# A change to a kernel

A Trainium2 kernel in raw Bass. Each change is traced through the code before it is run; then its result is given, and at the end why.

## The inputs

From the reference program:

~~~python
D_MODEL = 2048
BATCH = 1
SEQ = 256
DEPTH = 2
N_MIXERS = 2
N_HEADS = 8
HEAD_DIM = 128
V_DIM = 2 * HEAD_DIM
ATTN_WIDTH = N_HEADS * V_DIM
DIFF_QKV_COLS = 2 * N_HEADS * HEAD_DIM * 2 + N_HEADS * V_DIM
SW_GROUPS = ((128, 1), (512, 4), (2048, 16))
N_SW_GROUPS = len(SW_GROUPS)
SW_STEPS = 128
SW_GROUP_COLS = 2 * N_HEADS * HEAD_DIM + N_HEADS * V_DIM
BLOCK = 128
NUM_BUCKETS = 32
MAX_DISTANCE = 2048
D_FF = 5632
CONV_WIDTH = 3
EPS = 1e-6
NEG = -1e30
N_DIFF_LAYERS = (DEPTH + 1) // 2
N_DIL_LAYERS = DEPTH // 2
kernel_name = "hybrid_diffattn_dilated_convffn"
_drawn_inputs = setup_inputs
def setup_inputs(seed: int = 0) -> dict:
    key = jax.random.key(seed)
    ks = jax.random.split(key, 20)
    f32 = jnp.float32
    nrm = lambda k, shape, s: jax.random.normal(k, shape, f32) * s
    gain = lambda k, shape: 1.0 + 0.02 * jax.random.normal(k, shape, f32)
    return {
        "x": jax.random.normal(ks[0], (BATCH, SEQ, D_MODEL), f32),
        "rel_bias": nrm(ks[1], (NUM_BUCKETS, N_HEADS), 0.2),
        "ln_mix": gain(ks[2], (DEPTH, D_MODEL)),
        "ln_ffn": gain(ks[3], (DEPTH, D_MODEL)),
        "a_w_qkv": nrm(ks[4], (N_DIFF_LAYERS, D_MODEL, DIFF_QKV_COLS), D_MODEL ** -0.5),
        "a_q_norm": gain(ks[5], (N_DIFF_LAYERS, HEAD_DIM)),
        "a_k_norm": gain(ks[6], (N_DIFF_LAYERS, HEAD_DIM)),
        "a_lambda": nrm(ks[7], (N_DIFF_LAYERS, 4, HEAD_DIM), 0.1),
        "a_subln": gain(ks[8], (N_DIFF_LAYERS, V_DIM)),
        "a_w_o": nrm(ks[9], (N_DIFF_LAYERS, ATTN_WIDTH, D_MODEL), ATTN_WIDTH ** -0.5),
        "b_w_qkv": nrm(ks[10], (N_DIL_LAYERS, D_MODEL, N_SW_GROUPS * SW_GROUP_COLS), D_MODEL ** -0.5),
        "b_q_norm": gain(ks[11], (N_DIL_LAYERS, N_SW_GROUPS, HEAD_DIM)),
        "b_k_norm": gain(ks[12], (N_DIL_LAYERS, N_SW_GROUPS, HEAD_DIM)),
        "b_w_o": nrm(ks[13], (N_DIL_LAYERS, ATTN_WIDTH, D_MODEL), ATTN_WIDTH ** -0.5),
        "f_w_up": nrm(ks[14], (DEPTH, D_MODEL, 2 * D_FF), D_MODEL ** -0.5),
        "f_conv_w": nrm(ks[15], (DEPTH, CONV_WIDTH, 2 * D_FF), CONV_WIDTH ** -0.5),
        "f_conv_b": nrm(ks[16], (DEPTH, 2 * D_FF), 0.02),
        "f_w_down": nrm(ks[17], (DEPTH, D_FF, D_MODEL), D_FF ** -0.5),
    }
def setup_inputs(seed=0):
    import zlib
    import numpy as np
    out = dict(_drawn_inputs(seed))
    spreads = {}
    factors = {'ln_ffn': 3.289,
     'a_q_norm': 3.63,
     'a_k_norm': 4.001,
     'a_subln': 3.91,
     'b_q_norm': 23.109,
     'b_k_norm': 25.391,
     'f_conv_b': 3.319}
    for name, (base, spread) in spreads.items():
        noise = np.random.default_rng([zlib.crc32(name.encode()), seed]).standard_normal(out[name].shape)
        drawn = base * np.exp(spread * noise) if base else spread * noise
        out[name] = jnp.asarray(drawn.astype(out[name].dtype))
    for name, factor in factors.items():
        out[name] = (out[name] * factor).astype(out[name].dtype)
    return out
~~~

## The kernel

This version passes the check below. Parts that the changes do not touch are left out, as marked.

~~~python
import math
from contextlib import ExitStack, contextmanager
import numpy as np
import concourse.bass as bass
from concourse import mybir
F32 = mybir.dt.float32
F32R = mybir.dt.float32r
I32 = mybir.dt.int32
ALU = mybir.AluOpType
ACT = mybir.ActivationFunctionType
AX = mybir.AxisListType
P = 128
SEQ, D = 256, 2048
M = SEQ // P
KB = D // P
H, HD, VD = 8, 128, 256
F = 5632
FB = F // P
EPS = 1e-6
SCALE = HD ** -0.5
BUCKETS, MAX_DISTANCE = 32, 2048
GROUPS = ((128, 1), (512, 4), (2048, 16))
G = len(GROUPS)
MASKED = -1e30
LAM_INIT = 0.8 - 0.6 * math.exp(-0.3 * 0)
W = 2048
SLOTS = 4
LEAD = 2
# ... lines 29 to 35 stand in the diff
UP0 = (AO0 + OUT, 0)
DN0 = (UP0[0] + UP * UP_BLOCKS, 0)
B0 = DN0[0] + DOWN
BO0 = B0 + H * B_HEAD
UP0 = (UP0[0], BO0 + OUT)
DN0 = (DN0[0], UP0[1] + UP * UP_BLOCKS)
END = DN0[1] + DOWN
assert all(x % SLOTS == 0 for x in (A_HEAD, 2 * B_HEAD, 2 * UP, DOWN))
def up_entry(c):
    for first, end in zip(UP0, DN0):
        if first <= c < end:
            return (c - first) % UP
    return None
def kind(c):
    e = up_entry(c)
    return "std" if e is None else ENTRIES[e][0]
def by_dma(c):
    return up_entry(c) in BY_DMA
def loads_of(c):
    if A0 <= c < AO0:
        return 2 if (c - A0) % A_HEAD < 4 else 1
    if B0 <= c < BO0:
        return 3
    if up_entry(c) is not None:
        return 0 if kind(c) == "sum" else 2
    return 1
def landed(c):
    return 16 * sum(loads_of(i) for i in range(c % SLOTS, c + 1, SLOTS))
def lows(c):
    return sum(not by_dma(i) for i in range(c + 1))
def dma_lows(c):
    return sum(by_dma(i) for i in range(c + 1))
def sums(c):
    return sum(kind(i) == "sum" for i in range(c + 1))
TURN = 2 * UP
TURN_LOWS, TURN_DMA, TURN_SUMS = lows(UP0[0] + TURN) - lows(UP0[0]), 2 * len(BY_DMA), 2 * len(FAST)
def turn_loads(c):
    return landed(c + TURN) - landed(c) if c + TURN < DN0[0 if c < DN0[0] else 1] else 0
A_RATE, B_RATE, RATE = 16 * 3 // A_HEAD, 16 * 9 // B_HEAD, 16 // SLOTS
G_MIX, G_FFN, G_AQ, G_AK, G_BQ, G_BK, G_SUB = 0, 32, 64, 65, 66, 69, 72
GAINS = 74
ROW = 384
KINDS = 1 + G
A_STEPS = (0, 2, 3, 6)
A_LAST_STEPS = (0, 2, 3, 5)
B_STEPS = (2, 4, 6, 8)
B_LAST_STEPS = (1, 2, 4, 5)
MAGIC = 0x5F3759DF
NEWTON = 3
RSQRT_STEPS = 3 + 3 * NEWTON
def bucket_of(dist):
    exact = BUCKETS // 2
    n = max(dist, 0)
    if n < exact:
        return n
    return min(exact + int(math.log(n / exact) / math.log(MAX_DISTANCE / exact) * (BUCKETS - exact)), BUCKETS - 1)
def shape_tables():
    onehot = np.zeros((BUCKETS, ROW), np.float32)
    for i in range(ROW):
        onehot[bucket_of(SEQ - 1 - i), i] = 1.0
    dist = P + np.arange(P)[:, None] - np.arange(SEQ)[None, :]
    masks = np.zeros((P, KINDS, SEQ), np.float32)
    masks[:, 0][dist < 0] = MASKED
    for g, (_, dil) in enumerate(GROUPS):
        masks[:, 1 + g][(dist < 0) | (dist % dil != 0) | (dist > P * dil)] = MASKED
    return {"identity": np.eye(P, dtype=np.float32), "onehot": onehot, "masks": masks}
class Chain:
    def __init__(self, engine, sem):
        self.engine, self.sem, self.n, self.offset = engine, sem, 0, 0
    def step(self, instruction):
        instruction.then_inc(self.sem, 1)
        self.n += 1
    def settle(self):
        self.engine.wait_ge(self.sem, self.n + self.offset)
    @contextmanager
    def loop(self, turn, turns, steps):
        start, self.offset = self.n, turn * steps
        yield
        assert self.n - start == steps, (self.n - start, steps)
        self.n, self.offset = start + steps * turns, 0
def trunk(nc, x, rel_bias, ln_mix, ln_ffn, a_w_qkv, a_q_norm, a_k_norm, a_lambda, a_subln, a_w_o,
          b_w_qkv, b_q_norm, b_k_norm, b_w_o, f_w_up, f_conv_w, f_conv_b, f_w_down,
          identity, onehot, masks, out):
    bias_rows = nc.dram_tensor("bias_rows", (H, ROW), F32)
    bias_wide = nc.dram_tensor("bias_wide", (P, H, ROW), F32)
    with ExitStack() as ctx:
        def sb(name, shape, dt=F32):
            return ctx.enter_context(nc.sbuf_tensor(name, shape, dt))
        def sem(name):
            return ctx.enter_context(nc.semaphore(name))
        w_raw = sb("w_raw", [P, SLOTS, W])
        w_hi = sb("w_hi", [P, SLOTS, W], F32R)
        w_lo = sb("w_lo", [P, SLOTS, W], F32R)
        xT = sb("xT", [P, KB, 2, SEQ], F32R)
        mixT = sb("mixT", [P, 4, len(FAST), 2, P], F32R)
        resid = sb("resid", [P, M, D])
        ident = sb("ident", [P, P])
        gains = sb("gains", [P, GAINS])
        conv = sb("conv", [P, 2, 4, 2 * FB])
        sub_g = sb("sub_g", [P, 2])
        nlam = sb("nlam", [P, 1])
        small = sb("small", [P, 96])
        psum = ctx.enter_context(nc.psum_tensor("psum", [P, 8, 512], F32))
        phase = sb("phase", [P, 14848])
        def part(at, *dims):
            n = int(np.prod(dims))
            assert at + n <= 14848
            v = phase[:, at:at + n]
            if len(dims) == 2:
                v = v.rearrange("p (a b) -> p a b", b=dims[1])
            if len(dims) == 3:
                v = v.rearrange("p (a b c) -> p a b c", b=dims[1], c=dims[2])
            return v
        squared = part(0, M, D)
        a_qk = part(0, M, 512)
        a_sq = part(1024, M, 512)
        a_qT = part(2048, 2, SEQ)
        a_kT = part(2560, 2, SEQ)
        a_v = part(3072, M, VD)
        a_lg = part(3584, 768)
        a_a = part(4352, 384)
        a_aT = part(4736, 3, P)
        a_o = part(5120, M, VD)
        a_oT = part(5632, KB, SEQ)
        a_bias = part(9728, H, SEQ)
        b_raw = part(0, G * M, 512)
        b_qT = part(3072, G, SEQ)
        b_kT = part(3840, G, SEQ)
        b_v = part(4608, G * M, VD)
        b_lg = part(6144, 1152)
        b_pT = part(7296, 9, P)
        b_sq = part(7296, G * M, 256)
        b_bias = part(8960, G, SEQ)
        b_mask = part(9728, G, SEQ)
        b_row = part(10496, SEQ)
        b_oT = part(10752, KB, SEQ)
        hT = part(0, FB, SEQ)
        u = part(11264, 2 * M, 512)
        x_f32 = part(11264, 2 * len(FAST), SEQ)
        mix_f32 = part(12288, 4, len(FAST), P)
        c_gate = part(13312, 4, SEQ)
        t_onehot = part(5632, ROW)
        t_mask = part(6016, 1, SEQ)
        t_rows = part(6272, ROW)
        t_rel = part(6656, H)
        t_lam = part(11776, 4, HD)
        t_gain = part(12288, P)
        t_conv = part(12416, 8, P)
        t_prod = part(13440, 2, HD)
        ssp = small[:, 0:8]
        r_ss, r_r, r_t = small[:, 8:10], small[:, 10:12], small[:, 12:14]
        n_ss, n_r, n_t = small[:, 16:28], small[:, 28:40], small[:, 40:52]
        mx, nmx = small[:, 52:56], small[:, 56:60]
        den, rden, rneg = small[:, 60:64], small[:, 64:68], small[:, 68:70]
        o_ss, o_r = n_ss[:, 8:10], n_r[:, 8:10]
        lam_s, lam_e = small[:, 76:78], small[:, 78:80]
        x_in = [sem(f"x_in{q}") for q in range(4)]
        (
            ident_in, onehot_in, mask_in, rel_in, lam_in, gain_in, small_gain_in, conv_in
        ) = (sem(n) for n in (
            "ident_in", "onehot_in", "mask_in", "rel_in", "lam_in", "gain_in", "small_gain_in",
            "conv_in"))
        (
            pe_setup, bias_rows_made, bias_rows_out, bias_wide_out, a_row_in, a_bias_ready, b_mask_in,
            gains_ready, lam_prod, lam_exp, lam_ready, consts_ready
        ) = (sem(n) for n in (
            "pe_setup", "bias_rows_made", "bias_rows_out", "bias_wide_out", "a_row_in", "a_bias_ready",
            "b_mask_in", "gains_ready", "lam_prod", "lam_exp", "lam_ready", "consts_ready"))
        w_in = [sem(f"w_in{s}") for s in range(SLOTS)]
        hi_ready, lo_ready, used = sem("w_hi_ready"), sem("w_lo_ready"), sem("w_used")
        sum_ready, lo_negated, lo_added = sem("w_sum_ready"), sem("w_lo_negated"), sem("w_lo_added")
        mix_ready, mix_hi, mix_lo = sem("mix_ready"), sem("mix_hi"), sem("mix_lo")
        p1_out, combined, u_summed = sem("p1_out"), sem("combined"), sem("u_summed")
        dve_chain = sem("dve_chain")
        r_add, r_sq, r_rstd = (sem(n) for n in ("r_add", "r_sq", "r_rstd"))
        xT_ps, xT_hi, xT_lo = sem("xT_ps"), sem("xT_hi"), sem("xT_lo")
        xs_hi, xs_lo = sem("xs_hi"), sem("xs_lo")
        (a_qk_act, a_qk_dve, a_sq_ready, a_qkn, a_tqk, a_qT_ready, a_kT_ready, a_v_act, a_v_dve, a_scores,
         a_lg_ready, a_nmx, a_probs, a_diff, a_ta, a_aT_ready, a_pv, a_rstd, a_on, a_to, a_oT_act,
         a_oT_dve) = (sem(n) for n in (
             "a_qk_act", "a_qk_dve", "a_sq_ready", "a_qkn", "a_tqk", "a_qT_ready", "a_kT_ready", "a_v_act", "a_v_dve",
             "a_scores", "a_lg_ready", "a_nmx", "a_probs", "a_diff", "a_ta", "a_aT_ready", "a_pv", "a_rstd",
             "a_on", "a_to", "a_oT_act", "a_oT_dve"))
        (b_raw_act, b_raw_dve, b_sq_ready, b_qkn, b_vheld, b_tqk, b_qT_ready, b_kT_ready, b_scores, b_row_in, b_bias_ready,
         b_lg_ready, b_nmx, b_exp, b_rden, b_probs, b_tp, b_pT_act, b_pT_dve, b_pv, b_oT_act,
         b_oT_dve) = (sem(n) for n in (
             "b_raw_act", "b_raw_dve", "b_sq_ready", "b_qkn", "b_vheld", "b_tqk", "b_qT_ready", "b_kT_ready",
             "b_scores", "b_row_in", "b_bias_ready", "b_lg_ready", "b_nmx", "b_exp", "b_rden", "b_probs", "b_tp",
             "b_pT_act", "b_pT_dve", "b_pv", "b_oT_act", "b_oT_dve"))
        (gate_u, val_u, gate_t, val_t, gate_init, val_init, gate_taps, val_taps, silu_ready, h_ready) = (
            sem(n) for n in ("gate_u", "val_u", "gate_t", "val_t", "gate_init", "val_init", "gate_taps", "val_taps",
                             "silu_ready", "h_ready"))
        down_quarter = sem("down_quarter")
        out_done = sem("out_done")
        block = ctx.enter_context(nc.Block())
        def at_least(engine, s, value):
            if not (isinstance(value, int) and value <= 0):
                engine.wait_ge(s, value)
        def xT_bank(n, k):
            if n == 0:
                return 4 + k // 2 % 4
            return k // 2 if n == 1 else k // 2 ^ 4
        def is_turn(turn, n):
            return isinstance(turn, int) and turn == n
        def b_bank(g, odd):
            return 4 + 2 * ((g + odd) % 2)
        def up_bank(layer, odd, tile=0):
            return 4 * ((odd + layer) % 2) + 2 * tile
        def down_bank(layer, q):
            return (2 * q + 4 * (1 - layer)) % 8
        def out_bank(n, half):
            return 4 * half if n == 1 else 4 - 4 * half
        def block_of(prev, b):
            return bass.ds(prev * 4 + b, 1)
        def tiles_of(ring, slot):
            return ring[:, slot, :].rearrange("p (i c) -> p i c", i=4)
        def raw_read(engine, c, turn=0):
            if by_dma(c):
                engine.wait_ge(lo_added, 16 * dma_lows(c) + turn * (16 * TURN_DMA))
            else:
                at_least(engine, lo_ready, lows(c) + turn * TURN_LOWS)
        def lo_made(engine, c, turn=0):
            raw_read(engine, c, turn)
        def chunk_used(engine, c, more=0):
            engine.wait_ge(used, c + 1 + more)
        @block.sync
        def _(sp):
            def load_x(q):
                cols = slice(512 * q, 512 * (q + 1))
                src = x[0].rearrange("(m p) d -> p m d", p=P)[:, :, cols]
                sp.dma_start(resid[:, :, cols], src).then_inc(x_in[q], 16)
            def free_slot(c, more=0):
                at_least(sp, lo_ready, lows(c - SLOTS) + more)
            def load_a_head(c, h, more=0):
                for j in range(A_HEAD):
                    if isinstance(h, int) and j < 4:
                        load_x(j)
                    free_slot(c + j, more)
                    rows = a_w_qkv[0, 512 * (j % 4):512 * (j % 4 + 1), :]
                    slot = (c + j) % SLOTS
                    if j < 4:
                        tile = w_raw[:, slot, :].rearrange("p (k c) -> p k c", k=4)
                        for s in range(2):
                            src = rows[:, 2048 * s:2048 * (s + 1)].rearrange("(k p) c -> p k c", p=P)
                            sp.dma_start(tile[:, :, 256 * s:256 * (s + 1)],
                                         src[:, :, bass.ts(h, 256)]).then_inc(w_in[slot], 16)
                    else:
                        src = rows[:, 4096:6144].rearrange("(k p) c -> p k c", p=P)[:, :, bass.ts(h, 256)]
                        dst = w_raw[:, slot, 0:1024].rearrange("p (k c) -> p k c", k=4)
                        sp.dma_start(dst, src).then_inc(w_in[slot], 16)
            def load_b_head(c, h, more=0):
                for j in range(B_HEAD):
                    g, slot = j // 4, (c + j) % SLOTS
                    free_slot(c + j, more)
                    rows = b_w_qkv[0, 512 * (j % 4):512 * (j % 4 + 1), 4096 * g:4096 * (g + 1)]
                    dst = w_raw[:, slot, :].rearrange("p (k c) -> p k c", k=4)
                    for at, n, first in ((0, HD, 0), (HD, HD, 1024), (256, VD, 2048)):
                        src = rows[:, first:first + H * n].rearrange("(k p) c -> p k c", p=P)[:, :, bass.ts(h, n)]
                        sp.dma_start(dst[:, :, at:at + n], src).then_inc(w_in[slot], 16)
            def load_out(c, w):
                for j in range(OUT):
                    slot = (c + j) % SLOTS
                    free_slot(c + j)
                    src = w[0, 256 * (j % 8):256 * (j % 8 + 1), 1024 * (j // 8):1024 * (j // 8 + 1)].rearrange(
                        "(k p) c -> p k c", p=P)
                    dst = w_raw[:, slot, :].rearrange("p (k c) -> p k c", k=2)
                    sp.dma_start(dst, src).then_inc(w_in[slot], 16)
            def load_up_block(layer, c, t, turn=0):
                for e, (what, j) in enumerate(ENTRIES):
                    if what == "sum":
                        continue
                    slot = (c + e) % SLOTS
                    raw_read(sp, c + e - SLOTS, turn)
                    rows = f_w_up[layer, 256 * j:256 * (j + 1), :].rearrange("(k p) c -> p k c", p=P)
                    dst = tiles_of(w_raw, slot)
                    sp.dma_start(dst[:, 1:3, :], rows[:, :, 0:F][:, :, bass.ts(t, 512)]).then_inc(w_in[slot], 16)
                    sp.dma_start(dst[:, 0::3, :], rows[:, :, F:2 * F][:, :, bass.ts(t, 512)]).then_inc(w_in[slot], 16)
            def load_ffn(layer):
                c = UP0[layer]
                with sp.Fori(0, UP_BLOCKS // 2) as turn:
                    load_up_block(layer, c, turn * 2, turn)
                    load_up_block(layer, c + UP, turn * 2 + 1, turn)
                load_up_block(layer, c + UP * (UP_BLOCKS - 1), UP_BLOCKS - 1)
                c = DN0[layer]
                rows = f_w_down[layer].rearrange("(t j p) c -> p t j c", p=P, j=4)
                with sp.Fori(0, DOWN // 4) as t:
                    for j in range(4):
                        slot = (c + j) % SLOTS
                        free_slot(c + j, t * 4)
                        src = rows[:, bass.ts(t, 1), j, :].rearrange("p t c -> p (t c)")
                        sp.dma_start(w_raw[:, slot, :], src).then_inc(w_in[slot], 16)
            load_a_head(A0, 0)
            with sp.Fori(1, H) as h:
                load_a_head(A0 + A_HEAD, h, (h - 1) * A_HEAD)
            load_out(AO0, a_w_o)
            load_ffn(0)
            with sp.Fori(0, H) as h:
                load_b_head(B0, h, h * B_HEAD)
            load_out(BO0, b_w_o)
            load_ffn(1)
            for q in range(4):
                sp.wait_ge(r_add, 12 + q + 1)
                sp.dma_start(out[0].rearrange("(m p) d -> p m d", p=P)[:, :, 512 * q:512 * (q + 1)],
                             resid[:, :, 512 * q:512 * (q + 1)]).then_inc(out_done, 16)
            sp.wait_ge(out_done, 64)
        @block.gpsimd
        def _(pool):
            pool.dma_start(t_onehot[0:BUCKETS, :], onehot).then_inc(onehot_in, 16)
            pool.dma_start(t_rel[0:BUCKETS, :], rel_bias).then_inc(rel_in, 16)
            for at, g in ((G_AQ, a_q_norm), (G_AK, a_k_norm), (G_BQ, b_q_norm[0]), (G_BK, b_k_norm[0]),
                          (G_SUB, a_subln.rearrange("l (k e) -> (l k) e", e=P))):
                pool.dma_start(t_gain[at:at + g.shape[0], :], g).then_inc(small_gain_in, 16)
            for layer in range(2):
                pool.dma_start(t_conv[0:2 * FB, 4 * layer:4 * layer + 3, :],
                              f_conv_w[layer].rearrange("t (j e) -> j t e", e=P)).then_inc(conv_in, 16)
                pool.dma_start(t_conv[0:2 * FB, 4 * layer + 3, :],
                              f_conv_b[layer].rearrange("(j e) -> j e", e=P)).then_inc(conv_in, 16)
            pool.dma_start(t_lam, a_lambda.partition_broadcast(P).rearrange("p l a e -> p (l a) e")).then_inc(lam_in, 16)
            pool.dma_start(t_mask, masks[:, 0:1, :]).then_inc(mask_in, 16)
            def tables(first, heads):
                return bass.AP(bias_wide, first * ROW + P - 1, [[H * ROW - 1, P], [ROW, heads], [1, SEQ]])
            pool.wait_ge(bias_rows_made, 1)
            pool.dma_start(bias_rows[:, :], t_rows[0:H, :]).then_inc(bias_rows_out, 16)
            pool.wait_ge(bias_rows_out, 16)
            pool.dma_start(bias_wide[:, :, :],
                           bass.AP(bias_rows, 0, [[0, P], [ROW, H], [1, ROW]])).then_inc(bias_wide_out, 16)
            pool.wait_ge(bias_wide_out, 16)
            pool.dma_start(a_bias, tables(0, H)).then_inc(a_row_in, 16)
# ... lines 364 to 372 stand in the diff
                pool.dma_start(b_row, tables(h, 1)).then_inc(b_row_in, 16)
                pool.wait_ge(b_row_in, 16 * h + 16)
                if h > 0:
                    pool.wait_ge(b_lg_ready, h)
                nc.gpsimd.tensor_tensor(b_bias, b_row.unsqueeze(1).to_broadcast([P, G, SEQ]), b_mask,
                                        ALU.add).then_inc(b_bias_ready, 1)
                pool.wait_ge(b_raw_act, 3 * h + 3)
                pool.wait_ge(b_raw_dve, 3 * h + 3)
# ... lines 381 to 388 stand in the diff
                if c >= END:
                    return
                slot = c % SLOTS
                act.wait_ge(w_in[slot], landed(c) + more * rate)
                at_least(act, used, c - SLOTS + 1 + more)
                nc.scalar.activation(w_hi[:, slot, 0:width], w_raw[:, slot, 0:width], ACT.Copy).then_inc(hi_ready, 1)
            def split_up(c, turn):
                slot = c % SLOTS
                if kind(c) == "sum":
                    act.wait_ge(sum_ready, sums(c) + turn * TURN_SUMS)
                else:
                    act.wait_ge(w_in[slot], landed(c) + turn * turn_loads(c))
                act.wait_ge(used, c - SLOTS + 1 + turn * TURN)
                cols = slice(512 if kind(c) == "one" else 0, W)
                nc.scalar.activation(w_hi[:, slot, cols], w_raw[:, slot, cols], ACT.Copy).then_inc(hi_ready, 1)
                if by_dma(c):
                    nc.scalar.activation(w_lo[:, slot, :], w_raw[:, slot, :], ACT.Copy, scale=-1.0).then_inc(lo_negated, 1)
            def a_width(j):
                return W if j % A_HEAD < 4 else W // 2
            def squares(n, q):
                for m in range(M):
                    ins = nc.scalar.activation(squared[:, m, 512 * q:512 * (q + 1)], resid[:, m, 512 * q:512 * (q + 1)],
                                               ACT.Square, accum_out=ssp[:, 4 * m + q:4 * m + q + 1])
                ins.then_inc(r_sq, 1)
            def take_xT(n, gain, q):
                for k in range(4 * q, 4 * q + 4):
                    act.wait_ge(xT_ps, KB // 2 * n + k // 2 + 1)
                    at = 256 * (k % 2)
                    if n % 2 and k // 2 in FAST:
                        nc.scalar.activation(x_f32[:, 2 * FAST.index(k // 2) + k % 2, :],
                                             psum[:, xT_bank(n, k), at:at + 256], ACT.Copy,
                                             scale=gains[:, gain + k:gain + k + 1])
                    nc.scalar.activation(xT[:, k, 0, :], psum[:, xT_bank(n, k), at:at + 256], ACT.Copy,
                                         scale=gains[:, gain + k:gain + k + 1]).then_inc(xT_hi, 1)
            def begin(n, gain, j, before):
                if j == 0:
                    take_xT(n, gain, 2)
                    take_xT(n, gain, 3)
                if j < 2:
                    for q in range(max(before, 2 * j), 2 * j + 2):
                        if n > 0:
                            act.wait_ge(r_add, 4 * (n - 1) + q + 1)
                        squares(n, q)
            def a_take_qk(c, h, more=0):
                chunk_used(act, c, more)
                at_least(act, a_tqk, h)
                if is_turn(h, 0):
                    act.wait_ge(r_rstd, 1)
                nc.scalar.activation(a_qk[:, 0, :], psum[:, 0, :], ACT.Copy, scale=r_r[:, 0:1]).then_inc(a_qk_act, 1)
            def a_squares(h):
                if not is_turn(h, H):
                    act.wait_ge(a_qk_act, h + 1)
                    act.wait_ge(a_qk_dve, h + 1)
                    for i in range(8):
                        m, cols = i // 4, slice(HD * (i % 4), HD * (i % 4 + 1))
                        ins = nc.scalar.activation(a_sq[:, m, cols], a_qk[:, m, cols], ACT.Square,
                                                   accum_out=n_ss[:, i:i + 1])
                if not is_turn(h, 0):
                    act.wait_ge(a_pv, h)
                    at_least(act, a_to, h - 1)
                    for b in range(M):
                        ins = nc.scalar.activation(a_o[:, b, :], psum[:, 5, VD * b:VD * (b + 1)], ACT.Square,
                                                   accum_out=o_ss[:, b:b + 1])
                ins.then_inc(a_sq_ready, 1)
            def a_take_q(h):
                act.wait_ge(a_tqk, h + 1)
                at_least(act, a_scores, h)
                nc.scalar.activation(a_qT, psum[:, 4, :].rearrange("p (a b) -> p a b", a=2), ACT.Copy,
                                     scale=gains[:, G_AQ:G_AQ + 1]).then_inc(a_qT_ready, 1)
            def a_take_v(c, h, more=0):
                chunk_used(act, c, more)
                at_least(act, a_pv, h)
                nc.scalar.activation(a_v[:, 0, :], psum[:, 2, 0:VD], ACT.Copy, scale=r_r[:, 0:1]).then_inc(a_v_act, 1)
            def a_exp(h):
                act.wait_ge(a_nmx, h + 1)
                for i in range(2):
                    nc.scalar.activation(a_lg[:, 256 * i:256 * (i + 1)], a_lg[:, 256 * i:256 * (i + 1)], ACT.Exp,
                                         bias=nmx[:, i:i + 1], accum_out=den[:, i:i + 1])
                for i in range(2):
                    at = 512 + 128 * i
# ... lines 469 to 525 left out
            def out_proj(c, n, gain, oT, oT_act, oT_dve, attend, steps):
                chunk_used(act, c - 1)
                for j in range(OUT):
# ... lines 529 to 536 left out
                    if j == 7:
                        for q in range(2):
                            act.wait_ge(r_add, 4 * (n - 1) + q + 1)
# ... lines 540 to 629 left out
            def ffn(layer, n):
                c = UP0[layer]
# ... lines 632 to 638 left out
                down(layer, DN0[layer], n + 1)
# ... lines 640 to 718 left out
        def _(dve):
            chain = Chain(dve, dve_chain)
            def split(c, more=0, width=W):
                if c >= END:
                    return
                slot = c % SLOTS
                dve.wait_ge(hi_ready, c + 1 + more)
                nc.vector.tensor_tensor(w_lo[:, slot, 0:width], w_raw[:, slot, 0:width], w_hi[:, slot, 0:width],
                                        ALU.subtract).then_inc(lo_ready, 1)
            def split_up(c, turn):
                if by_dma(c):
                    return
                slot = c % SLOTS
                dve.wait_ge(hi_ready, c + 1 + turn * TURN)
                cols = slice(512 if kind(c) == "one" else 0, W)
                nc.vector.tensor_tensor(w_lo[:, slot, cols], w_raw[:, slot, cols], w_hi[:, slot, cols],
                                        ALU.subtract).then_inc(lo_ready, 1)
            def add_weights(c, to, turn):
                b, t = tiles_of(w_raw, c % SLOTS), tiles_of(w_raw, to % SLOTS)
                dve.wait_ge(w_in[c % SLOTS], landed(c) + turn * turn_loads(c))
                raw_read(dve, to - SLOTS, turn)
                chain.step(nc.vector.tensor_tensor(t[:, 0:2, :], b[:, 1::2, :], b[:, 0:1, :].to_broadcast([P, 2, 512]),
                                                   ALU.add))
                chain.settle()
                chain.step(nc.vector.tensor_tensor(t[:, 2, :], t[:, 0, :], b[:, 3, :], ALU.add))
                chain.settle()
                nc.vector.tensor_tensor(t[:, 3, :], t[:, 2, :], b[:, 2, :], ALU.add).then_inc(sum_ready, 1)
            def mix_x(n, layer):
# ... lines 747 to 755 left out
                nc.vector.tensor_tensor(s4, s2, a12, ALU.add).then_inc(mix_ready, 1)
# ... lines 757 to 759 left out
            def combine(c, turn, layer, odd, tg):
# ... lines 761 to 763 left out
                chain.step(nc.vector.tensor_tensor(u[:, 1, :], p6, u[:, 0, :], ALU.add))
# ... lines 765 to 767 left out
                nc.vector.tensor_tensor(u[:, 1, :], p7, u[:, 1, :], ALU.add)
                nc.vector.tensor_tensor(u[:, 3, :], u[:, 2, :], p7, ALU.subtract).then_inc(combined, 1)
            def sum_u(c, turn, layer, odd, tg):
                chunk_used(dve, c, turn * TURN)
                dve.wait_ge(combined, tg + 1)
                for i in range(2 * M):
                    nc.vector.tensor_tensor(u[:, i, :], psum[:, up_bank(layer, odd) + i, :], u[:, i, :],
                                            ALU.add).then_inc(u_summed, 1)
            def a_width(j):
                return W if j % A_HEAD < 4 else W // 2
            def rsqrt(dst, src, tmp, means, ready):
                chain.settle()
                for i, (cols, mean) in enumerate(means):
                    ins = nc.vector.tensor_scalar(src[:, cols], src[:, cols], mean, EPS, ALU.mult, ALU.add)
# ... lines 782 to 786 left out
                chain.step(nc.vector.tensor_scalar(dst.bitcast(I32), tmp.bitcast(I32), -1, MAGIC, ALU.mult, ALU.add))
                for i in range(NEWTON):
# ... lines 789 to 794 left out
                    ins = nc.vector.scalar_tensor_tensor(out=dst, in0=tmp, scalar=1.5, in1=dst, op0=ALU.add,
# ... lines 796 to 800 left out
            def rstd(n):
                dve.wait_ge(r_sq, 4 * (n + 1))
                chain.step(nc.vector.tensor_reduce(r_ss, ssp.rearrange("p (m q) -> p m q", m=M), AX.X, ALU.add))
# ... lines 804 to 819 left out
            def add_quarter(q, banks):
                for m in range(M):
                    r = resid[:, m, 512 * q:512 * (q + 1)]
                    ins = nc.vector.tensor_tensor(r, psum[:, banks[m], :], r, ALU.add)
                ins.then_inc(r_add, 1)
# ... lines 825 to 850 left out
            def a_softmax(h):
# ... lines 852 to 855 left out
                nc.vector.scalar_tensor_tensor(
                    out=lg1, in0=psum[:, 6, :].rearrange("p (a b) -> p a b", a=2), scalar=SCALE,
                    in1=bias.to_broadcast([P, 2, SEQ]), op0=ALU.mult, op1=ALU.add)
                nc.vector.scalar_tensor_tensor(
                    out=lg0, in0=psum[:, 7, 0:256].rearrange("p (a b) -> p a b", a=2), scalar=SCALE,
                    in1=bias[:, :, P:SEQ].to_broadcast([P, 2, P]), op0=ALU.mult, op1=ALU.add).then_inc(a_lg_ready, 1)
# ... lines 862 to 875 left out
                for b, (at, n) in enumerate(((512, 128), (0, 256))):
                    to = 0 if b == 0 else 128
                    ins = nc.vector.scalar_tensor_tensor(
                        out=a_a[:, to:to + n], in0=a_lg[:, at + n:at + 2 * n], scalar=rneg[:, b:b + 1],
                        in1=a_a[:, to:to + n], op0=ALU.mult, op1=ALU.add)
# ... lines 881 to 944 left out
            def taps(layer, odd, tile, t, tg):
# ... lines 946 to 950 left out
                for b in range(4):
                    ch = bass.ds(t * 4 + (FB * tile + b), 1)
                    dve.wait_ge((gate_init, val_init)[tile], 4 * tg + 2 * (b // 2) + 2)
                    chain.step(nc.vector.scalar_tensor_tensor(
                        out=row(b, 1), in0=moved(b, 1), scalar=conv[:, layer, 1, ch], in1=row(b, 1),
                        op0=ALU.mult, op1=ALU.add))
                chain.settle()
                for b in range(4):
                    ch = bass.ds(t * 4 + (FB * tile + b), 1)
                    ins = nc.vector.scalar_tensor_tensor(
                        out=row(b, 2), in0=moved(b, 2), scalar=conv[:, layer, 0, ch], in1=row(b, 2),
                        op0=ALU.mult, op1=ALU.add)
# ... lines 963 to 1033 left out
            def ffn(layer, n):
                c = UP0[layer]
# ... lines 1036 to 1042 left out
                down(layer, DN0[layer])
# ... lines 1044 to 1049 left out
            def b_norm(h):
                dve.wait_ge(b_sq_ready, h + 1)
                chain.step(nc.vector.tensor_reduce(n_ss, b_sq.rearrange("p m (s e) -> p (m s) e", e=HD), AX.X, ALU.add))
# ... lines 1053 to 1057 left out
            def b_attend(j, h, steps):
# ... lines 1059 to 1068 left out
                if j == steps[1]:
# ... lines 1070 to 1073 left out
                    for dst, src, bias in (
# ... lines 1075 to 1077 left out
                        ins = nc.vector.scalar_tensor_tensor(out=dst, in0=src, scalar=SCALE, in1=bias, op0=ALU.mult,
                                                             op1=ALU.add)
# ... lines 1080 to 1119 left out
            def make_lambda():
                dve.wait_ge(lam_in, 16)
                for i in range(2):
                    ins = nc.vector.tensor_tensor_reduce(t_prod[:, i, :], t_lam[:, 2 * i, :], t_lam[:, 2 * i + 1, :], 1.0,
                                                         0.0, ALU.mult, ALU.add, lam_s[:, i:i + 1])
# ... lines 1125 to 1153 left out
        def _(pe):
            def part_of(ring, slot, at, n):
                return ring[:, slot, at:at + n]
            def transpose_resid(n, q):
# ... lines 1158 to 1161 left out
                else:
                    pe.wait_ge(r_add, 4 * (n - 1) + q + 1)
# ... lines 1164 to 1173 left out
            def moving(c, more, blocks, n, outs, first, last, second_free=None):
                slot = c % SLOTS
                pe.wait_ge(lo_ready, lows(c) + more)
                for i, k in enumerate(blocks):
                    for t, banks in enumerate(outs):
                        at = (i * len(outs) + t) * n
                        hi, lo = part_of(w_hi, slot, at, n), part_of(w_lo, slot, at, n)
# ... lines 1181 to 1273 left out
            def product(x, m, c, tile, o, start=False, stop=False):
                xh, xl = (x[:, h, P * m:P * (m + 1)] for h in range(2))
                hi, lo = (part_of(ring, c % SLOTS, 512 * tile, 512) for ring in (w_hi, w_lo))
# ... lines 1277 to 1327 left out
            def down_part(layer, c, more, slot_k, quarters, first=False, last=False):
                slot = c % SLOTS
                pe.wait_ge(lo_ready, lows(c) + more)
                for q in quarters:
                    hi, lo = part_of(w_hi, slot, 512 * q, 512), part_of(w_lo, slot, 512 * q, 512)
# ... lines 1333 to 1368 left out
            def ffn(layer, n):
                c = UP0[layer]
# ... lines 1371 to 1377 left out
                down(layer, DN0[layer])
# ... lines 1379 to 1487 left out
~~~

## The check

Each version is built for the chip and then run in the instruction-level simulator with its race detector on. The run must end, and the outputs must be finite and agree with the reference within bounds. A version can fail by a data race, a semaphore race, a deadlock, NaN or inf, wrong values, a read of memory that it has not written, or a refusal by the build. The simulator fills memory that was never written with NaN and refuses most reads of bytes that still belong to an earlier tile.

## Change 1, to the kernel above

~~~diff
--- before.py
+++ after.py
@@ -29,7 +29,7 @@
 ENTRIES = (("std", 0), ("std", 1), ("std", 2), ("std", 3), ("one", 4), ("std", 5), ("sum", 4), ("one", 6), ("sum", 6),
            ("std", 7))
 FAST = (4, 6)
-BY_DMA = ()
+BY_DMA = (2, 3)
 A_HEAD, B_HEAD, OUT, UP, UP_BLOCKS, DOWN = 8, 12, 16, len(ENTRIES), FB // 4, FB
 A0 = 0
 AO0 = A0 + H * A_HEAD
@@ -364,9 +364,6 @@
             pool.wait_ge(a_row_in, 16)
             pool.wait_ge(mask_in, 16)
             nc.gpsimd.tensor_tensor(a_bias, a_bias, t_mask.to_broadcast([P, H, SEQ]), ALU.add).then_inc(a_bias_ready, 1)
-            pool.wait_ge(r_add, 8)
-            pool.dma_start(b_mask, masks[:, 1:KINDS, :]).then_inc(b_mask_in, 16)
-            pool.wait_ge(b_mask_in, 16)
             def b_head(h):
                 if h > 0:
                     pool.wait_ge(b_bias_ready, h)
@@ -381,8 +378,19 @@
                 if h > 0:
                     pool.wait_ge(b_pv, h)
                 nc.gpsimd.tensor_copy(b_v, b_raw[:, :, 256:512]).then_inc(b_vheld, 1)
+            def up(layer):
+                for c in range(UP0[layer], DN0[layer]):
+                    if by_dma(c):
+                        pool.wait_ge(lo_negated, dma_lows(c))
+                        pool.dma_start(w_lo[:, c % SLOTS, :], w_raw[:, c % SLOTS, :],
+                                       accum_op=ALU.add).then_inc(lo_added, 16)
+            up(0)
+            pool.wait_ge(r_add, 8)
+            pool.dma_start(b_mask, masks[:, 1:KINDS, :]).then_inc(b_mask_in, 16)
+            pool.wait_ge(b_mask_in, 16)
             for h in range(H):
                 b_head(h)
+            up(1)
         @block.scalar
         def _(act):
             def split(c, more=0, width=W, rate=RATE):
~~~

### Trace

1. Hunks in order.
 - `BY_DMA = (2, 3)`: up entries 2 and 3 of each ten-chunk block now take their low part by DMA. It alters `lows`, `dma_lows`, `TURN_LOWS`, `TURN_DMA`, and the branches of `raw_read` and of both `split_up` functions. Buffers `w_raw`, `w_lo`; semaphores `lo_negated`, `lo_added`, `lo_ready`.
 - The `r_add` wait and `b_mask` load leave their place after `a_bias_ready`.
 - `up(layer)` is added on the gpsimd queue: wait `lo_negated`, accumulate `w_raw` into `w_lo`, increment `lo_added` by 16. Order is now `up(0)`, `b_mask` load, the heads, `up(1)`.

2. Values. ACT writes `w_hi` as the rounded copy of `w_raw`, then `w_lo` with `scale=-1.0`, the negated rounded copy. The DMA adds raw, giving raw minus hi, which is what the DVE subtract gave. Entries 2 and 3 are "std", so the full 2048 columns are written both by ACT and by the DMA. Values agree.

3. Legality. `w_lo` is F32R and `w_raw` is F32, so the DMA casts and accumulates. The Trainium skill's DMA page ties both features to GpSimd-issued DMAs, and this one is issued from `pool`. Each side is SBUF with 128 partitions in dim 0. Whether the builder takes both in one DMA is not stated there.

4. Counts. UP = 10, UP_BLOCKS = 11, TURN = 20. `TURN_LOWS` counts 20 chunks less 4, giving 16; `TURN_DMA` = 4. For c = UP0-4 the shift covers UP0-3..UP0+16, with by-DMA entries 2, 3, 12, 13, again 16. First block: entry 2 waits `lo_added` 16, entry 3 waits 32. Turn 1: 80 and 96. A middle turn, 3: 208 and 224. The last block, static, entries 2 and 3: `dma_lows` 21 and 22, so 336 and 352. `up(0)` issues 22 DMAs, total 352, and layer 1 continues to 704. Counts match.

5. Do other waits on `lo_ready` meet a by-DMA chunk? `free_slot` at DN0 uses c-4, entries 6 to 9 of the last block, none by DMA. `moving` and `down_part` use `lows`, which excludes such chunks. DVE `add_weights` to entry 6 calls `raw_read` on entry 2 and gets the `lo_added` branch. The products' call to `lo_made` is not printed.

6. Does the moved `b_mask` load lose protection? `pool.wait_ge(r_add, 8)` moves with it and still precedes the load. `r_add` reaches 8 after the first FFN, whose up DMAs precede it on this queue. Had the wait stayed before `up(0)`, the FFN would have needed Pool while Pool needed the FFN; the move avoids that cycle. `up(1)` after the heads follows the same order as the chunks.

7. Are slots reused safely? ACT's negated write waits `used` for c-SLOTS+1, so PE has finished the slot's old `w_lo`. SP's reload of `w_raw` at entry 6 or 7 goes through `raw_read`; for entry 7 it waits `lo_added` 32, and entry 6 is written by DVE after 16. The `w_hi` copy precedes the negation on ACT, a FIFO engine, so `lo_negated` covers both.

8. Is a threshold of 16 a proof that entry 2's DMA has landed? `up` waits only `lo_negated` 1, issues DMA 2, waits `lo_negated` 2, issues DMA 3. Nothing on Pool waits `lo_added`. ACT's negation for entry 3 needs `w_in[slot]` and `used` through the chunk before entry 0; neither needs DMA 2 done. So both can be in flight, both incrementing `lo_added`. The DMA page says each transfer climbs its semaphore by one per engine and that two in flight on one semaphore can let a wait pass before the earlier has landed; the same queue gives no order. For example ten increments from DMA 2 plus six from DMA 3 meet the wait of 16.

9. Who waits 16? DVE's `raw_read(dve, to - SLOTS, turn)` for entry 6, which then overwrites the `w_raw` slot DMA 2 may still read. The wait for 32 is sound in the first block, and the next pair is separated: entry 12's negation waits `used` through entry 8, and PE's `w_lo` use of the earlier pair comes first if `lo_made` guards it. The pair within each block remains exposed, in every one of 22 blocks. Elsewhere the kernel keeps `w_in` per slot and `x_in` per quarter, so this semaphore is the odd one.

10. Weighing: arithmetic, progress and slot reuse close. The overlap of two adjacent accumulating DMAs on `lo_added` does not close: an intermediate wait can be met by different increments. The consequent overwrite of raw data is the same fault's effect, met after the wait. A builder refusal of cast plus accumulate remains a smaller possibility. The forecast is a semaphore race.

Verdict before the run: it fails with a semaphore race (chance of passing: 33 in 100).

### Result

The version failed with a semaphore race.

~~~text
SemaphoreRace: Pool (I-1076) increments semaphore 133:w_lo_added from 16 to 32 and is not ordered after PE (I-8552)'s wait for it >= 16, which can be met by Pool (I-1074) (incremented it to 16) and also by this update: on hardware the wait may pass after either.
~~~

## Trying a fix

Step 8 found this fault: Pool's I-1074 takes `w_lo_added` to 16 and I-1076 from 16 to 32, unordered. The waiter named is PE's I-8552, besides the DVE of step 9. Each DMA must follow its predecessor's full count; one Pool wait covers all waiters.

~~~diff
--- before.py
+++ after.py
@@ -383,4 +383,5 @@
                     if by_dma(c):
                         pool.wait_ge(lo_negated, dma_lows(c))
+                        at_least(pool, lo_added, 16 * (dma_lows(c) - 1))
                         pool.dma_start(w_lo[:, c % SLOTS, :], w_raw[:, c % SLOTS, :],
                                        accum_op=ALU.add).then_inc(lo_added, 16)
~~~

The second DMA now starts only after `lo_added` holds 16, so its increments follow those that PE counted; the same holds through 704, across the layers too. The first DMA has threshold 0 and `at_least` skips it. The added wait depends only on an issued DMA, so it adds no cycle. The remaining risk is a hidden race or an error in a left-out line, such as a consumer of `w_lo`, or the accumulate into F32R. Chance of passing: 83 in 100.

The patched version passed the check.

The run confirms that waiting for the previous DMA's full count removes the race; nothing was run on a chip. The patch cures the fault and keeps every DMA of the change. It gives up the overlap of the two additions in a block. "Each DMA must follow its predecessor's full count" is too strong: on one semaphore, a DMA ordered after every wait for its predecessor's count is safe too, and separate semaphores for the two entries would keep their counts apart. The same wait could stand on Pool right after each `dma_start`.

## Why change 1 failed

An increment that a wait did not count is safe when it is ordered after that wait, or after the increments that the wait counted; this later one was neither. Pool's queue orders the issue of its DMAs, not their landing. Before the change the DVE subtractions raised `lo_ready` by one each, on one in-order engine, so no later increment could stand in for an earlier one.

A chip could be harmed: the Trainium skill's DMA page says two in-flight DMAs sharing one semaphore can let a wait pass early, so PE may read partly added `w_lo`.

The trace in hindsight. The forecast was right, and step 8 decided it.

Step 9's "this semaphore is the odd one" is false: `small_gain_in` takes five DMAs and `conv_in` four, though their waits are not printed. Its "Who waits 16? DVE's `raw_read`" names a true waiter, but the reported one is PE, whose call step 5 noted as unprinted. Step 7's words about SP's reload at entry 6 are wrong for that entry: `load_up_block` skips a "sum", and DVE writes that slot, as the end of the same sentence says.

Recounted numbers hold: `TURN_LOWS` 16, `TURN_DMA` 4, waits 80 and 96, 208 and 224, 336 and 352, total 704, and 22 blocks. Step 3's doubt is settled: the patched version keeps the casting, accumulating DMA and passed the check, so the builder accepts both in one DMA and the outputs agree.

To carry over. When work moves to DMAs that share one completion semaphore, check that the second's increments are ordered after each wait for the first's count, or after the first's full count has arrived; matching totals do not order the two.
